# A change to a kernel

A Trainium2 kernel in raw Bass. Each change is traced through the code before it is run; then its result is given, and at the end why.

## The inputs

From the reference program:

~~~python
D_MODEL = 1024
BATCH = 1
SEQ = 256
DEPTH = 2
D_MIX = D_MODEL
CONV_DIM = D_MIX // 2
CONV_GROUPS = 8
CONV_WIDTH = 31
GLA_HEADS = 4
GLA_VAL_DIM = D_MIX // 2
GLA_HEAD_V = GLA_VAL_DIM // GLA_HEADS
GLA_KEY_DIM = GLA_VAL_DIM // 2
GLA_HEAD_K = GLA_KEY_DIM // GLA_HEADS
GATE_RANK = 16
GATE_TAU = 16.0
GLA_CHUNK = 64
IN_COLS = 2 * CONV_DIM + 2 * GLA_KEY_DIM + 2 * GLA_VAL_DIM + GATE_RANK
MEM_LEN = 256
X_HEADS = 4
X_HEAD_DIM = D_MODEL // X_HEADS
D_FF = int(math.ceil(8 * D_MODEL / 3 / 256) * 256)
DEEPNORM_ALPHA = (2 * DEPTH) ** 0.25
DEEPNORM_BETA = (8 * DEPTH) ** -0.25
LN_EPS = 1e-5
GRID_W = 64
CTX_LEN = 256
N_MIXERS = 2
N_MLA_LAYERS = (DEPTH + N_MIXERS - 1) // N_MIXERS
N_POOL_LAYERS = DEPTH // N_MIXERS
MLA_HEADS = 8
QK_NOPE_DIM = 128
QK_ROPE_DIM = 64
V_HEAD_DIM = 128
Q_LORA_RANK = 384
KV_LORA_RANK = 256
MLA_IN_DIM = Q_LORA_RANK + KV_LORA_RANK + QK_ROPE_DIM
ROPE_THETA = 10000.0
Q_BLOCK = 128
POOL_WINDOWS = (2, 4, 8, 16)
N_POOL_GROUPS = 4
def setup_inputs(seed=0):
    out = dict(first_inputs(seed))
    for name, value in second_inputs(seed + 1).items():
        if name != "x":
            out[name + "_2"] = value
    return out
def setup_inputs(seed=0):
    import zlib
    import numpy as np
    out = dict(_drawn_inputs(seed))
    spreads = {}
    factors = {'b_a': 8.0,
     'conv_b': 4.563,
     'conv_ln_g': 6.587,
     'conv_ln_b': 7.6,
     'gla_norm_g': 7.462,
     'ctx_2': 6.357,
     'c_ctx_2': 3.205,
     'b_mod_2': 3.349,
     'mla_q_norm_2': 8.0,
     'mla_kv_norm_2': 8.0,
     'mla_w_uq_2': 4.354,
     'pool_scale_2': 4.647}
    for name, (base, spread) in spreads.items():
        noise = np.random.default_rng([zlib.crc32(name.encode()), seed]).standard_normal(out[name].shape)
        drawn = base * np.exp(spread * noise) if base else spread * noise
        out[name] = __import__('jax').numpy.asarray(drawn.astype(out[name].dtype))
    for name, factor in factors.items():
        out[name] = (out[name] * factor).astype(out[name].dtype)
    return out
~~~

## The kernel

This version passes the check below. Parts that the changes do not touch are left out, as marked.

~~~python
from collections import deque
from contextlib import ExitStack
import numpy as np
import concourse.bass as bass
from concourse import mybir
F32 = mybir.dt.float32
U32 = mybir.dt.uint32
ALU = mybir.AluOpType
ACT = mybir.ActivationFunctionType
AX_X = mybir.AxisListType.X
P = 128
D = 1024
KD = D // P
T = 256
TT = T // P
DEPTH = 2
ALPHA = (2 * DEPTH) ** 0.25
LN_EPS, RMS_EPS = 1e-5, 1e-6
# ... lines 19 to 21 left out
GF = GH * GK // P
# ... lines 23 to 25 left out
FF = 2816
KF = FF // P
MH, NOPE, ROPE, VD = 8, 128, 64, 128
QL, KVL = 384, 256
GROUPS, WINDOWS = 4, (2, 4, 8, 16)
PH, NK, TOPK = 8, 128, 16
NEXP = NK * NK
PANEL = KD * 4 * P
SLOTS = 4
AHEAD = 2
NBANK = 4
NEG = -3.0e38
# ... lines 38 to 46 stand in the diff
            + [("pq", 0), ("pk", 0), ("pq", 1), ("pq", 2), ("pq", 3)])
NPANELS = DEPTH * len(A_PANELS) + len(B_PANELS) + len(C_PANELS)
A_TILES = ([("xk", i) for i in range(4)] + [("glu", i) for i in range(8)] + [("qk", i) for i in range(4)]
# ... lines 50 to 63 left out
           + [("pt", 14), ("pt", 15)] + [("wo", i) for i in range(8)] + PEER_TILES)
C_TILES = ([("out", i) for i in range(4)] + [("pin", i) for i in range(8)] + [("grp", i) for i in range(8)] + [("pout", i) for i in range(8)]
# ... lines 66 to 82 stand in the diff
ARENA = 28928
LN_W = [("xc", KD * T), ("sq", KD * T), ("sd", T), ("rstd", T)]
A_MEM, A_END = columns(LN_W + [
    ("xk", KD * T), ("xv", TT * D), ("mix", KD * T),
# ... lines 87 to 93 left out
X_MEM, X_END = columns([("pad", A_SHARE), ("qx", KD * T), ("p", 8 * T), ("pt", XH * TT * T), ("ox", KD * T)])
F_MEM, F_END = columns([("pad", A_SHARE), ("sg", 4 * T), ("hid", KF * T)])
# ... lines 96 to 117 left out
class Buffers:
    def __init__(self, panel_list, landed_before=()):
        at = {"pk": panel_list.index(("pk", 0)), **{f"pq{i}": panel_list.index(("pq", i)) for i in range(1, 4)}}
        queue = deque(("near", i) for i in range(HOME))
        last, uses = {}, dict(landed_before)
        self.place, self.landed, self.after, self.panel = [], [], [], []
# ... lines 124 to 140 left out
class Ring:
# ... lines 142 to 144 left out
    def at(self, stage, i):
        n = self.order[(stage, i)]
        return n % NBANK, n // NBANK
def build_program(nc, panels, vec_a, vec_b, consts, mask_in, acts, tables, c_rows, out):
    with ExitStack() as ctx:
# ... lines 150 to 152 left out
        def sem(name):
            if name not in sems:
                sems[name] = ctx.enter_context(nc.semaphore(name))
            return sems[name]
        ring = sb("weight_ring", SLOTS * PANEL)
        xT = sb("xT", KD * T)
        memT = sb("memT", KD * T)
        ones = sb("ones", P)
        cst = sb("cst", NCONST)
        mask = sb("causal_mask", P, U32)
        va = sb("va", NVEC_A)
        vb = sb("vb", NVEC_B)
        eps = sb("eps", 3)
        modT = sb("modT", DEPTH * 96)
        small = sb("small", 144)
# ... lines 168 to 170 left out
        M = [ctx.enter_context(nc.psum_tensor(f"misc{b}", [P, 512], F32)) for b in range(4)]
        def cut(mem, name, pat=None, **kw):
            ap = arena[:, mem[name]]
            return ap.rearrange(pat, **kw) if pat else ap
        x3 = xT[:, :].rearrange("p (f t) -> p f t", f=KD)
        mem3 = memT[:, :].rearrange("p (f t) -> p f t", f=KD)
# ... lines 177 to 179 left out
        xc = cut(A_MEM, "xc", "p (f t) -> p f t", f=KD)
        sq = cut(A_MEM, "sq", "p (f t) -> p f t", f=KD)
        sd, rstd = cut(A_MEM, "sd"), cut(A_MEM, "rstd")
        def vcol(tensor, table, name, i=0):
            c = table[name].start + i
            return tensor[:, c:c + 1]
        def panels_landed(n, ahead=AHEAD):
            return 16 * (n // SLOTS + (n % SLOTS >= ahead))
# ... lines 188 to 190 left out
            def panel(self, stage, i):
                while self.list[self.n][0] == "mod":
                    self.n += 1
                assert self.list[self.n] == (stage, i), (self.list[self.n], stage, i)
                n, self.n = self.n, self.n + 1
                if n >= self.ahead:
                    self.pe.wait_ge(sem(f"panel_landed{n % SLOTS}"), panels_landed(n, self.ahead))
                return ring[:, (n % SLOTS) * PANEL:(n % SLOTS + 1) * PANEL]
# ... lines 199 to 205 left out
            def feature_tiles(self, w, stage, first, count, K, rhs, N, ready=None):
                for j in range(count):
                    bank = self.bank(stage, first + j)
                    for k in range(K):
                        c = (j * K + k) * P
                        if ready and j == 0:
                            ready(k)
                        ins = nc.tensor.matmul(bank[:, 0:N], w[:, c:c + P], rhs[:, k, 0:N],
                                               start=(k == 0), stop=(k == K - 1))
                    self.filled(ins, stage, first + j)
# ... lines 216 to 258 left out
        def norm_act(act, ln, n, dst, tensor, table, g, b, off=0, func=ACT.Identity, between=None):
# ... lines 260 to 271 left out
        centre_sum, shift_sum, square_sum = M[0][:, 0:T], M[1][:, 0:T], M[3][:, T:2 * T]
        def centre(f):
            nc.vector.scalar_tensor_tensor(out=xc[:, f, :], in0=centre_sum, scalar=-1.0 / (4 * P), in1=x3[:, f, :],
                                           op0=ALU.mult, op1=ALU.add).then_inc(sem("norm_centred"), 1)
        def half_sum_pe(pe, nth):
            pe.wait_ge(sem("norm_half"), 3 * nth + 3)
            nc.tensor.matmul(centre_sum, ones[:, :], rstd, start=True, stop=True).then_inc(sem("norm_centre"), 1)
        def last_sums_pe(pe, nth):
            pe.wait_ge(sem("norm_tail"), 2 * nth + 2)
            nc.tensor.matmul(shift_sum, ones[:, :], sd, start=True, stop=False)
            pe.wait_ge(sem("norm_squares"), 6 * nth + 6)
            nc.tensor.matmul(square_sum, ones[:, :], sq[:, 0, :], start=True, stop=False)
            pe.wait_ge(sem("norm_centred"), KD * nth + KD)
            nc.tensor.matmul(shift_sum, ones[:, :], xc[:, KD - 1, :], start=False, stop=True
                             ).then_inc(sem("norm_shift"), 1)
            pe.wait_ge(sem("norm_sq"), KD * nth + KD)
            nc.tensor.matmul(square_sum, ones[:, :], sq[:, KD - 1, :], start=False, stop=True
                             ).then_inc(sem("norm_square"), 1)
        def statistics_dve(dve, nth, f, x_made):
            def add_square(g):
                dve.wait_ge(sem("norm_sq"), KD * nth + g + 1)
                if g > 1:
                    dve.wait_ge(sem("norm_squares"), 6 * nth + g - 1)
# ... lines 295 to 297 left out
            if f == 1:
                nc.vector.tensor_tensor(rstd, x3[:, 0, :], x3[:, 1, :], ALU.add).then_inc(sem("norm_half"), 1)
            if f in (2, 3):
                dve.wait_ge(sem("norm_half"), 3 * nth + f - 1)
                nc.vector.tensor_tensor(rstd, rstd, x3[:, f, :], ALU.add).then_inc(sem("norm_half"), 1)
            if f == 4:
                dve.wait_ge(sem("norm_centre"), nth + 1)
# ... lines 305 to 308 left out
            if f == 5:
                dve.wait_ge(sem("norm_centred"), KD * nth + 6)
                nc.vector.tensor_tensor(sd, xc[:, 4, :], xc[:, 5, :], ALU.add).then_inc(sem("norm_tail"), 1)
                for g in (1, 2, 3):
                    add_square(g)
            if f == 6:
                dve.wait_ge(sem("norm_centred"), KD * nth + 7)
                dve.wait_ge(sem("norm_tail"), 2 * nth + 1)
                nc.vector.tensor_tensor(sd, sd, xc[:, 6, :], ALU.add).then_inc(sem("norm_tail"), 1)
                for g in (4, 5, 6):
                    add_square(g)
        def squares_act(act, nth):
            for f in range(KD):
                act.wait_ge(sem("norm_centred"), KD * nth + f + 1)
                nc.scalar.activation(sq[:, f, :], xc[:, f, :], ACT.Square).then_inc(sem("norm_sq"), 1)
        def apply_dve(dve, nth, summed=None):
# ... lines 325 to 327 left out
            dve.wait_ge(sem("norm_shift_sq"), nth + 1)
            for f in range(2):
                shift(f)
            if summed is not None:
                dve.wait_ge(sem("norm_square"), summed + 1)
# ... lines 333 to 336 left out
            dve.wait_ge(sem("norm_sd"), nth + 1)
            nc.vector.reciprocal(rstd, sd).then_inc(sem("norm_rstd"), 1)
            dve.wait_ge(sem("norm_rstd"), nth + 1)
            for f in range(KD):
                if f >= 4:
# ... lines 342 to 348 stand in the diff
            act.wait_ge(sem("norm_variance"), nth + 1)
# ... lines 350 to 357 stand in the diff
            nc.scalar.activation(eps[:, 2:3], eps[:, 0:1], ACT.Sqrt)
        class Reader:
# ... lines 360 to 365 left out
            def free(self, ins, stage, i):
                ins.then_inc(sem(f"bank_read{self.tiles.at(stage, i)[0]}"), 1)
            def read_wait(self, stage, i):
                b, use = self.tiles.at(stage, i)
                self.eng.wait_ge(sem(f"bank_read{b}"), use + 1)
        def stream(sp, panel_list, tiles, base, following, beside=None, ahead=AHEAD):
            rd, n = Reader(sp, tiles), len(panel_list)
            def wait_used(stage, i):
                if stage == "mod":
                    sp.wait_ge(sem("mod_summed"), i + 1)
                else:
                    rd.full(*LAST_TILE.get((stage, i), (stage, 4 * i + 3)))
            def load(j, slot, landed):
                sp.dma_start(ring[:, slot * PANEL:(slot + 1) * PANEL],
                             panels[bass.ds(base + j, 1)].rearrange("a p c -> (a p) c")).then_inc(sem(landed), 16)
            for j in range(ahead, n):
# ... lines 382 to 398 stand in the diff
                for name in names[part::4]:
                    eng.sem_clear(sems[name])
            with nc.Block() as block:
                @block.sync
                def _(sp):
                    clear(sp, 0)
                @block.gpsimd
                def _(pool):
                    clear(pool, 1)
                @block.vector
                def _(dve):
                    clear(dve, 2)
# ... lines 411 to 455 stand in the diff
        mix = cut(A_MEM, "mix", "p (f t) -> p f t", f=KD)
        gq, gk = (cut(A_MEM, n, "p (f t) -> p f t", f=GF) for n in ("q", "k"))
        r = cut(A_MEM, "r", "p (f t) -> p f t", f=CF)
        v = cut(A_MEM, "v", "p (a n) -> p a n", a=TT)
# ... lines 460 to 467 left out
        xk = cut(A_MEM, "xk", "p (f t) -> p f t", f=KD)
# ... lines 469 to 472 left out
        oxx = cut(X_MEM, "ox", "p (f t) -> p f t", f=KD)
        sg = cut(F_MEM, "sg", "p (f t) -> p f t", f=4)
        hid = cut(F_MEM, "hid", "p (f t) -> p f t", f=KF)
        nmax, rsum, rinv = small[:, 0:16], small[:, 16:32], small[:, 32:48]
# ... lines 477 to 500 stand in the diff
                    pe.wait_ge(sem("vec_landed"), 16)
                    for k in range(KD):
                        ins = nc.tensor.matmul(M[0][0:RANK, 0:T], w_low[:, k, :], x3[:, k, :],
# ... lines 504 to 508 left out
                        ins = nc.tensor.matmul(M[1][:, f * T:(f + 1) * T], w_a2[:, f * P:(f + 1) * P],
                                               low[0:RANK, :], start=True, stop=True)
# ... lines 511 to 517 stand in the diff
                            c = (a * GF + f) * P
                            ins = nc.tensor.transpose(M[2][:, c:c + P], gf["kd"][:, f, a * P:(a + 1) * P], ident)
# ... lines 520 to 563 left out
                    e.feature_tiles(xk1, "xk", 4, 1, KD, mem3, T)
# ... lines 565 to 568 left out
                    e.feature_tiles(xk1[:, KD * P:], "xk", 5, 1, KD, mem3, T)
# ... lines 570 to 572 left out
                    full_panel("mix", 0, mix, mixed)
                    def second_panel(stage, rhs, nth):
                        w = e.panel(stage, 1)
                        e.feature_tiles(w, stage, 4, 1, KD, rhs, T)
# ... lines 577 to 583 stand in the diff
                    full_panel("xq", 1, x3)
                    for h in range(XH):
                        for k in range(2):
                            rd.read_wait("xq", 2 * h + k)
                            rd.read_wait("xk", 2 * h + k)
# ... lines 589 to 604 left out
                    for f in range(KD):
                        rd.read_wait("pt", f // 2)
                        bank = e.bank("ox", f)
                        for m in range(TT):
                            ins = nc.tensor.matmul(bank[:, 0:T], xv[:, m, f * P:(f + 1) * P], ptx[:, f // 2, m, :],
# ... lines 610 to 632 stand in the diff
                    def keys(first, count):
                        for i in range(first, first + count):
                            ins = nc.scalar.activation(xk[:, i, :], rd.full("xk", i)[:, 0:T], ACT.Copy)
                            rd.free(ins, "xk", i)
                    def values(first, count):
                        for i in range(first, first + count):
# ... lines 639 to 647 stand in the diff
                    act.wait_ge(sem("low_filled"), 1)
                    nc.scalar.activation(low[0:RANK, :], M[0][0:RANK, 0:T], ACT.Copy).then_inc(sem("low_read"), 1)
                    for i in range(4):
                        dst = (gq if i < GF else gk)[:, i % GF, :]
# ... lines 652 to 657 stand in the diff
                                             bias=vcol(va, VEC_A, "b_a", f)).then_inc(sem("z_made"), 1)
# ... lines 659 to 661 left out
                    nc.scalar.activation(flat["za"], flat["za"], ACT.Exp, scale=-1.0).then_inc(sem("act_gate"), 1)
                    act.wait_ge(sem("act_gate"), 2)
                    nc.scalar.activation(flat["za"], flat["za"], ACT.Ln, bias=1.0).then_inc(sem("act_gate"), 1)
# ... lines 665 to 668 left out
                    nc.scalar.activation(flat["ep"], flat["bc"], ACT.Exp, scale=1.0 / 16.0).then_inc(sem("ep_made"), 1)
                    nc.scalar.activation(flat["en"], flat["bc"], ACT.Exp, scale=-1.0 / 16.0).then_inc(sem("en_made"), 1)
                    act.wait_ge(sem("bd_made"), GF)
                    nc.scalar.activation(flat["ed"], flat["ed"], ACT.Exp, scale=1.0 / 16.0).then_inc(sem("ed_made"), 1)
# ... lines 673 to 676 left out
                    nc.scalar.activation(cut(A_MEM, "kdt"), M[2][:, :], ACT.Copy).then_inc(sem("kdt_read"), 1)
                    act.wait_ge(sem("c_landed"), 16)
                    nc.scalar.activation(cut(A_MEM, "cs"), cut(A_MEM, "cs"), ACT.Silu).then_inc(sem("c_ready"), 1)
# ... lines 680 to 682 left out
                    for h in range(GH):
                        bank = rd.full("o", h)
                        nc.scalar.activation(sq[:, 4 + h, :], bank[:, 0:T], ACT.Square).then_inc(sem("osq_made"), 1)
                        ins = nc.scalar.activation(o[:, h, :], bank[:, 0:T], ACT.Copy)
                        rd.free(ins, "o", h)
                    keys(4, 1)
                    for p in range(2):
                        act.wait_ge(sem("rms_filled"), 2 * p + 2)
                        nc.scalar.activation(rs[:, 2 * p:2 * p + 2, :].rearrange("p h t -> p (h t)"), M[1 + p][:, :],
# ... lines 692 to 699 stand in the diff
                        rd.free(ins, "xq", i)
# ... lines 701 to 706 left out
                    for h in range(XH):
                        ins = nc.scalar.activation(ptx[:, h, :, :].rearrange("p m t -> p (m t)"),
# ... lines 709 to 725 stand in the diff
                def _(dve):
                    rd = Reader(dve, A_TILES)
# ... lines 728 to 740 left out
                    def conv_pair(f0):
# ... lines 742 to 744 left out
                        for j in range(TAPS):
                            if f0 and j == 12:
                                decayed()
                            for i in (f0, f0 + 1):
# ... lines 749 to 758 left out
                                    ins.then_inc(sem("conv_made"), 1)
# ... lines 760 to 772 stand in the diff
                    nc.vector.tensor_tensor(flat["z"], flat["z"], flat["za"], ALU.subtract).then_inc(sem("gate"), 1)
                    dve.wait_ge(sem("gate"), 2)
                    for f in range(GF):
                        nc.vector.tensor_tensor_scan(gf["bc"][:, f, :], cst[:, CONST["scan"]], gf["z"][:, f, :], 0.0,
# ... lines 777 to 781 left out
                    for i in range(2):
                        cs = slice(i * half, (i + 1) * half)
                        nc.vector.tensor_tensor(edc[:, cs, :],
                                                bcc[:, cs, CHUNK - 1:CHUNK].broadcast_to([P, half, CHUNK]),
                                                bcc[:, cs, :], ALU.subtract).then_inc(sem("bd_made"), 1)
# ... lines 787 to 822 left out
                    for h in range(GH):
                        dve.wait_ge(sem("o_scaled"), h + 1)
                        rd.read_wait("r", h)
                        nc.vector.scalar_tensor_tensor(out=mix[:, CF + h, :], in0=o[:, h, :],
                                                       scalar=vcol(va, VEC_A, "gla_g"), in1=r[:, h, :],
                                                       op0=ALU.mult, op1=ALU.mult).then_inc(sem("gated"), 1)
                    dve.wait_ge(sem("c_ready"), 1)
                    def modulation(i):
                        n = A_PANELS.index(("mod", i))
                        dve.wait_ge(sem(f"panel_landed{n % SLOTS}"), panels_landed(n))
                        for j in range(4):
                            w = ring[:, (n % SLOTS) * PANEL + j * D:(n % SLOTS) * PANEL + (j + 1) * D]
                            f = 4 * i + j
                            for c in ((1, 0) if f < 2 * KD else (0,)):
# ... lines 837 to 843 left out
                                else:
                                    ins = nc.vector.tensor_tensor_reduce(
# ... lines 846 to 862 stand in the diff
                        nc.vector.tensor_reduce(nmax[:, i:i + 1], bank[:, 0:T], AX_X, ALU.max, negate=True
# ... lines 864 to 869 left out
                                                ).then_inc(sem("px_made"), 1)
# ... lines 871 to 888 stand in the diff
        lng, lnb = VEC_B["ln_g"].start, VEC_B["ln_b"].start
        POST = {"g": slice(lng, lng + 32), "b": slice(lnb, lnb + 32)}
        ht = memT[:, :].rearrange("p (a n) -> p a n", a=TT)
# ... lines 892 to 1012 left out
            def beside(s):
                nonlocal w
                if s in (0, 32):
                    w = e.panel("pq", 2 + s // 32)
                if s == 40:
                    key_scores(2)
                if s < 64:
                    query(w, 8 + s // KD, s % KD)
                if s == 68:
                    key_scores(3)
                if 72 <= s < 80:
                    turned_rows(2 + (s - 72) // 4, s % 4)
                if s in (84, 88, 92, 96):
                    key_scores(4 + (s - 84) // 4)
# ... lines 1027 to 1056 left out
            def beside(s0):
                if s0 % KD == 2 and 10 <= s0 <= 66:
                    query(8 + (s0 - 10) // KD)
                if s0 == 42:
                    key_scores(2)
                if s0 == 70:
                    key_scores(3)
                if s0 in (78, 82):
                    turned_rows(2 + (s0 - 78) // 4)
                if s0 in (86, 90, 94, 98):
                    key_scores(4 + (s0 - 86) // 4)
# ... lines 1068 to 1172 left out
        with nc.Block() as block:
            @block.sync
            def _(sp):
                sp.dma_start(hh[:, :, T:2 * T], acts[2].rearrange("p (f t) -> p f t", f=KD)
                             ).then_inc(sem("ctx_landed"), 16)
                stream(sp, B_PANELS, B_TILES, DEPTH * len(A_PANELS), False)
            @block.tensor
            def _(pe):
# ... lines 1181 to 1246 left out
                for i in range(2):
                    e.feature_tiles(e.panel("wo", i), "wo", 4 * i, 4, KD, oxb, T,
                                    None if i else lambda k: pe.wait_ge(sem("ox_read"), k + 1))
                norm_pe(pe, "ln1", lambda f: pe.wait_ge(sem("res_made"), f + 1), x3, KD)
                peer_pe(e, rd)
# ... lines 1252 to 1258 stand in the diff
                    nc.scalar.activation(hh[:, f, T:2 * T], hh[:, f, T:2 * T], ACT.Identity,
                                         scale=mod_part(0, 1, f, 1), bias=mod_part(0, 0, f, 1)
                                         ).then_inc(sem("hc_made"), 1)
                for i in range(3):
                    bank = rd.full("zi", i)
                    nc.scalar.activation(sq[:, i, :], bank[:, 0:T], ACT.Square).then_inc(sem("lsq_made"), 1)
# ... lines 1265 to 1278 left out
                for i in range(16):
                    dst = qn[:, i, :] if i < MH else qr[:, i - MH, :]
# ... lines 1281 to 1283 left out
                def softmax(h):
                    for a in range(TT):
# ... lines 1286 to 1290 left out
                        ins = nc.scalar.activation(pb[:, n % 4, :], bank[:, :], ACT.Exp, scale=MSCALE,
                                                   bias=nmax[:, n:n + 1], accum_out=rsum[:, n:n + 1])
# ... lines 1293 to 1308 left out
            def _(dve):
# ... lines 1310 to 1317 left out
                for f in range(KD):
                    dve.wait_ge(sem("norm_out"), f + 1)
# ... lines 1320 to 1386 left out
            def _(pool):
                peer_pool(pool, Reader(pool, B_TILES), rows_b)
# ... lines 1389 to 1415 left out
        PAD = max(WINDOWS) // 2
# ... lines 1417 to 1423 left out
        with nc.Block() as block:
            @block.sync
            def _(sp):
                stream(sp, C_PANELS, C_TILES, DEPTH * len(A_PANELS) + len(B_PANELS), False, ahead=0)
                sp.wait_ge(sem("ln3_out"), KD)
                sp.dma_start(out, xT[:, :]).then_inc(sem("out_written"), 16)
                sp.wait_ge(sem("out_written"), 16)
            @block.gpsimd
            def _(pool):
                nc.gpsimd.memset(zp[:, :, 0:PAD], 0.0).then_inc(sem("pad_set"), 1)
                nc.gpsimd.memset(zp[:, :, PAD + T:], 0.0).then_inc(sem("pad_set"), 1)
                peer_pool(pool, Reader(pool, C_TILES), rows_c)
# ... lines 1436 to 1470 left out
            def _(act):
                rd = Reader(act, C_TILES)
                out_act(act, rd, "out", 0, "gated")
                norm_act(act, "ln1", KD, x3, vb, POST, "g", "b", off=KD)
                act.wait_ge(sem("ln1_out"), KD)
                for f in range(0, KD, 2):
                    nc.scalar.activation(hc3[:, f, :], x3[:, f, :], ACT.Identity, scale=mod_part(1, 1, f),
                                         bias=mod_part(1, 0, f)).then_inc(sem("even_made"), 1)
                for f in range(KD):
                    rd.free(nc.scalar.activation(zp[:, f, PAD:PAD + T], rd.full("pin", f)[:, 0:T], ACT.Copy), "pin", f)
                for f in range(KD):
                    rd.free(nc.scalar.activation(yg[:, f, :], rd.full("grp", f)[:, 0:T], ACT.Copy,
                                                 scale=vcol(vb, VEC_B, "pool_scale", f)), "grp", f)
                gated_act(act, rd, "pout", 1, 2)
                norm_act(act, "ln2", KD, x3, vb, POST, "g", "b", off=2 * KD)
                peer_act(act, rd)
                out_act(act, rd, "end", 1, "gated2")
                norm_act(act, "ln3", KD, x3, vb, POST, "g", "b", off=3 * KD)
            @block.vector
            def _(dve):
# ... lines 1491 to 1500 left out
                for g, w in enumerate(WINDOWS):
# ... lines 1502 to 1504 left out
                    dst, other = s1, s2
                    while size < w:
# ... lines 1507 to 1511 left out
                        src, dst, other, size = dst, other, dst, 2 * size
                    at = PAD - w // 2
# ... lines 1514 to 1530 left out
def by_partition(v):
    return np.moveaxis(v.reshape(*v.shape[:-1], -1, P), -1, 0).reshape(P, -1)
def feature_panel(w, tiles):
    k = w.shape[0] // P
    parts = [w[:, c].reshape(k, P, P).transpose(1, 0, 2).reshape(P, -1) for c in tiles]
    return pad(np.concatenate(parts, axis=1))
def token_panel(w):
    return pad(w.reshape(-1, P, w.shape[1]).transpose(1, 0, 2).reshape(P, -1))
def pad(w):
    return np.pad(w, ((0, 0), (0, PANEL - w.shape[1])))
def tile(i):
    return slice(i * P, (i + 1) * P)
def lay_out(a):
    panels = []
    cuts = np.cumsum([0, CONV, CONV, GH * GK, GH * GK, GH * GV, GH * GV, RANK])
    for l in range(DEPTH):
# ... lines 1547 to 1552 stand in the diff
            "qk": lambda i: feature_panel(np.concatenate([q, k], axis=1), [tile(j) for j in range(4)]),
            "v": lambda i: token_panel(v),
            "r": lambda i: feature_panel(r, [tile(j) for j in range(4)]),
            "xk": lambda i: feature_panel(wk, [tile(4 * i + j) for j in range(4)]),
# ... lines 1557 to 1563 stand in the diff
        panels += [made[s](i) for s, i in A_PANELS]
    wz, wu, wkv = a["mla_w_in_2"][0], a["mla_w_uq_2"][0], a["mla_w_ukv_2"][0]
# ... lines 1566 to 1586 left out
    made = {
        "pin": four(a["pool_w_in_2"][0]), "pout": four(a["pool_w_out_2"][0]),
        "grp": lambda i: pad(np.concatenate([feature_panel(grp[j // 2], [tile(j % 2)])[:, :2 * P] for j in range(8)],
# ... lines 1590 to 1603 stand in the diff
    acts = np.stack([feature_major(a["x"][0]), feature_major(a["mem"][0]), feature_major(a["ctx_2"][0])])
    return {"panels": np.stack(panels), "vec_a": vec_a, "vec_b": vec_b, "consts": shape_constants(),
            "mask": causal_mask(), "acts": acts,
            "tables": np.concatenate([a["peer_u_2"], a["peer_v_2"]], axis=2).reshape(DEPTH * NEXP, 2 * D),
            "c_rows": np.tile(np.concatenate([a["c_2"][0], a["c_ctx_2"]]), (P, 1))}
# ... lines 1609 to 1623 left out
    return np.concatenate([np.eye(P, dtype=np.float32), cos, sin, scan, iota, inv], axis=1).astype(np.float32)
# ... lines 1625 to 1634 left out
~~~

## The check

Each version is built for the chip and then run in the instruction-level simulator with its race detector on. The run must end, and the outputs must be finite and agree with the reference within bounds. A version can fail by a data race, a semaphore race, a deadlock, NaN or inf, wrong values, a read of memory that it has not written, or a refusal by the build. The simulator fills memory that was never written with NaN and refuses most reads of bytes that still belong to an earlier tile.

## Change 1, to the kernel above

~~~diff
--- before.py
+++ after.py
@@ -38,9 +38,11 @@
 A_PANELS = [("xk", 0), ("glu", 0), ("glu", 1), ("qk", 0), ("v", 0), ("r", 0), ("xv", 0), ("xv", 1), ("xk", 1),
             ("mix", 0), ("mix", 1), ("xq", 0), ("xq", 1), ("mod", 0), ("xo", 0), ("xo", 1)]
 for i in range(11):
-    A_PANELS += [("fi", i)] + ([("mod", 1 + i)] if i < 8 else [])
-for i in range(8):
-    A_PANELS += [("fo", i)] + ([("mod", 9 + i // 2)] if i in (0, 2, 4) else [])
+    A_PANELS += [("fi", i), ("mod", 1 + i)]
+FO_CHUNKS = 4 * KD
+FO_PANELS = -(-KD * KF // FO_CHUNKS)
+A_PANELS += [("fo", i) for i in range(FO_PANELS)]
+assert len(A_PANELS) % SLOTS == 0
 B_PANELS = ([("zi", 0), ("zi", 1), ("uq", 0), ("uq", 1), ("ukv", 0), ("wo", 0), ("wo", 1)]
             + [("pq", 0), ("pk", 0), ("pq", 1), ("pq", 2), ("pq", 3)])
 C_PANELS = ([("pin", 0), ("pin", 1), ("grp", 0), ("pout", 0), ("pout", 1)]
@@ -66,17 +68,17 @@
            + PEER_TILES + [("end", i) for i in range(4)])
 LAST_TILE = {("v", 0): ("v", 1), ("xv", 0): ("xv", 1), ("xv", 1): ("xv", 3), ("zi", 1): ("zi", 6), ("uq", 0): ("uq", 7),
              ("uq", 1): ("uq", 15), ("ukv", 0): ("vm", 7), ("grp", 0): ("grp", 7), ("pk", 0): ("ps", 7),
-             **{("fo", i): ("fo", i) for i in range(8)}}
+             **{("fo", i): ("fo", min(((i + 1) * FO_CHUNKS - 1) // KF, KD - 1)) for i in range(FO_PANELS)}}
 def columns(widths):
     at, out = 0, {}
     for name, w in widths:
         out[name] = slice(at, at + w)
         at += w
     return out, at
-VEC_A, NVEC_A = columns([("before_g", 8), ("before_b", 8), ("ln1_g", 8), ("ln1_b", 8), ("ln2_g", 8), ("ln2_b", 8),
+VEC_A, NVEC_A = columns([("ln1_g", 8), ("ln1_b", 8), ("ln2_g", 8), ("ln2_b", 8),
                          ("conv_w", CF * TAPS), ("conv_b", CF), ("cln_g", CF), ("cln_b", CF), ("gla_g", 1),
                          ("b_a", GF), ("w_low", KD * RANK), ("w_a2", GH * GK), ("b_mod", 48)])
-VEC_B, NVEC_B = columns([("before_g", 8), ("before_b", 8), ("ln_g", 32), ("ln_b", 32),
+VEC_B, NVEC_B = columns([("before_g", 24), ("before_b", 24), ("ln_g", 32), ("ln_b", 32),
                          ("q_norm", 3), ("kv_norm", 2), ("pool_scale", 8)])
 CONST, NCONST = columns([("ident", P), ("cos", 2 * T), ("sin", 2 * T), ("scan", T), ("iota", TOPK),
                          ("invcnt", GROUPS * T)])
@@ -342,7 +344,7 @@
                     shift(f)
                 dve.wait_ge(sem("norm_shifted"), KD * nth + f + 1)
                 nc.vector.tensor_tensor(xc[:, f, :], xc[:, f, :], rstd, ALU.mult).then_inc(sem("norm_scaled"), 1)
-        def apply_act(act, nth, tensor, table, g, b, summed=None, beside=None):
+        def apply_act(act, nth, tensor, table, g, b, summed=None, beside=None, off=0):
             if summed is not None:
                 act.wait_ge(sem("norm_shift"), summed + 1)
             nc.scalar.activation(rstd, shift_sum, ACT.Square, scale=1.0 / D).then_inc(sem("norm_shift_sq"), 1)
@@ -350,8 +352,8 @@
             nc.scalar.activation(sd, sd, ACT.Sqrt, bias=eps[:, 0:1]).then_inc(sem("norm_sd"), 1)
             for f in range(KD):
                 act.wait_ge(sem("norm_scaled"), KD * nth + f + 1)
-                nc.scalar.activation(x3[:, f, :], xc[:, f, :], ACT.Identity, scale=vcol(tensor, table, g, f),
-                                     bias=vcol(tensor, table, b, f)).then_inc(sem("norm_out"), 1)
+                nc.scalar.activation(x3[:, f, :], xc[:, f, :], ACT.Identity, scale=vcol(tensor, table, g, off + f),
+                                     bias=vcol(tensor, table, b, off + f)).then_inc(sem("norm_out"), 1)
                 if beside:
                     beside(f)
         def sqrt_table():
@@ -382,17 +384,13 @@
                 if j >= SLOTS:
                     wait_used(*panel_list[j - SLOTS])
                 load(j, j % SLOTS, f"panel_landed{j % SLOTS}")
-                if beside and j == SLOTS - 1:
-                    beside()
+                if beside:
+                    beside(j)
             if following:
                 for j in range(AHEAD):
                     wait_used(*panel_list[max(i for i in range(n) if i % SLOTS == j)])
                     load(n + j, j, "next_landed")
                 sp.wait_ge(sem("next_landed"), 16 * AHEAD)
-        def first_panels(sp, base):
-            for j in range(AHEAD):
-                sp.dma_start(ring[:, j * PANEL:(j + 1) * PANEL], panels[base + j]).then_inc(sem("next_landed"), 16)
-            sp.wait_ge(sem("next_landed"), 16 * AHEAD)
         def clear_semaphores():
             names = [name for name in sems if not name.startswith("row_landed")]
             def clear(eng, part):
@@ -411,45 +409,6 @@
                 @block.scalar
                 def _(act):
                     clear(act, 3)
-        with nc.Block() as block:
-            @block.sync
-            def _(sp):
-                sp.dma_start(xT[:, :], acts[0]).then_inc(sem("x_landed"), 16)
-                sp.dma_start(memT[:, :], acts[1]).then_inc(sem("mem_landed"), 16)
-                sp.dma_start(vb[:, :], vec_b).then_inc(sem("vec_landed"), 16)
-                first_panels(sp, 0)
-                sp.wait_ge(sem("mem_landed"), 16)
-                sp.wait_ge(sem("vec_landed"), 16)
-            @block.gpsimd
-            def _(pool):
-                nc.gpsimd.memset(ones[:, :], 1.0).then_inc(sem("ones_set"), 1)
-                nc.gpsimd.memset(eps[:, 0:1], LN_EPS).then_inc(sem("eps_set"), 1)
-                nc.gpsimd.memset(eps[:, 1:2], RMS_EPS).then_inc(sem("eps_set"), 1)
-                nc.gpsimd.memset(small[:, 48:144], 0.0)
-            @block.tensor
-            def _(pe):
-                pe.wait_ge(sem("ones_set"), 1)
-                pe.wait_ge(sem("x_landed"), 16)
-                for f in range(4):
-                    ins = nc.tensor.matmul(centre_sum, ones[:, :], x3[:, f, :], start=(f == 0), stop=(f == 3))
-                ins.then_inc(sem("norm_centre"), 1)
-                for f in range(KD):
-                    pe.wait_ge(sem("norm_sq"), f + 1)
-                    nc.tensor.matmul(square_sum, ones[:, :], sq[:, f, :], start=(f == 0), stop=(f == KD - 1))
-                for f in range(4, KD):
-                    nc.tensor.matmul(shift_sum, ones[:, :], xc[:, f, :], start=(f == 4), stop=(f == KD - 1))
-            @block.vector
-            def _(dve):
-                dve.wait_ge(sem("x_landed"), 16)
-                dve.wait_ge(sem("norm_centre"), 1)
-                for f in range(KD):
-                    centre(f)
-            @block.scalar
-            def _(act):
-                act.wait_ge(sem("eps_set"), 2)
-                sqrt_table()
-                squares_act(act, 0)
-        clear_semaphores()
         glu = cut(A_MEM, "glu", "p (f t) -> p f t", f=CF)
         sig = cut(A_MEM, "sig", "p (f t) -> p f t", f=4)
         cy = cut(A_MEM, "cy", "p (f t) -> p f t", f=CF)
@@ -477,24 +436,41 @@
         conv_w = va[:, VEC_A["conv_w"]].rearrange("p (f j) -> p f j", f=CF)
         w_low = va[:, VEC_A["w_low"]].rearrange("p (k n) -> p k n", k=KD)
         w_a2 = va[0:RANK, VEC_A["w_a2"]]
-        with nc.Fori(0, DEPTH) as layer:
+        for layer in range(DEPTH):
+            first = layer == 0
+            head = 1 if first else 0
             with nc.Block() as block:
                 @block.sync
                 def _(sp):
-                    sp.dma_start(va[:, :], vec_a[bass.ds(layer, 1)].rearrange("a p c -> (a p) c")
-                                 ).then_inc(sem("vec_landed"), 16)
-                    sp.dma_start(cst[:, :], consts).then_inc(sem("const_landed"), 16)
-                    sp.dma_start(mask[:, :], mask_in).then_inc(sem("const_landed"), 16)
-                    def conditions():
-                        sp.dma_start(cut(A_MEM, "cs"), c_rows).then_inc(sem("c_landed"), 16)
-                    stream(sp, A_PANELS, A_TILES, layer * len(A_PANELS), True, conditions)
+                    def others(j):
+                        if first and j == 0:
+                            sp.dma_start(memT[:, :], acts[1]).then_inc(sem("mem_landed"), 16)
+                            sp.dma_start(vb[:, :], vec_b).then_inc(sem("vecb_landed"), 16)
+                        if j == 2:
+                            sp.dma_start(va[:, :], vec_a[layer]).then_inc(sem("vec_landed"), 16)
+                        if j == 3:
+                            if first:
+                                sp.dma_start(cst[:, :], consts).then_inc(sem("const_landed"), 16)
+                                sp.dma_start(mask[:, :], mask_in).then_inc(sem("const_landed"), 16)
+                            sp.dma_start(cut(A_MEM, "cs"), c_rows).then_inc(sem("c_landed"), 16)
+                    if first:
+                        sp.dma_start(xT[:, :], acts[0]).then_inc(sem("x_landed"), 16)
+                    stream(sp, A_PANELS, A_TILES, layer * len(A_PANELS), True, others, 0 if first else AHEAD)
                 @block.tensor
                 def _(pe):
-                    e = PE(pe, A_PANELS, A_TILES)
+                    e = PE(pe, A_PANELS, A_TILES, 0 if first else AHEAD)
                     rd = Reader(pe, A_TILES)
                     def full_panel(stage, i, rhs, ready=None):
                         e.feature_tiles(e.panel(stage, i), stage, 4 * i, 4, KD, rhs, T, ready)
-                    full_panel("xk", 0, mem3)
+                    if first:
+                        pe.wait_ge(sem("ones_set"), 1)
+                        half_sum_pe(pe, 0)
+                        pe.wait_ge(sem("mem_landed"), 16)
+                    w = e.panel("xk", 0)
+                    e.feature_tiles(w, "xk", 0, 1, KD, mem3, T)
+                    if first:
+                        last_sums_pe(pe, 0)
+                    e.feature_tiles(w[:, KD * P:], "xk", 1, 3, KD, mem3, T)
                     e.four_tiles(e.panel("glu", 0), "glu", 0, KD, x3, T,
                                  lambda k: pe.wait_ge(sem("norm_out"), k + 1))
                     full_panel("glu", 1, x3)
@@ -511,7 +487,8 @@
                     ins.then_inc(sem("z_filled"), 1)
                     e.token_tiles(e.panel("v", 0), "v", 0, TT, KD, x3)
                     full_panel("r", 0, x3)
-                    pe.wait_ge(sem("const_landed"), 32)
+                    if first:
+                        pe.wait_ge(sem("const_landed"), 32)
                     pe.wait_ge(sem("kd_made"), 1)
                     for a in range(TT):
                         for f in range(GF):
@@ -577,7 +554,7 @@
                         half_sum_pe(pe, nth)
                         e.feature_tiles(w[:, KD * P:], stage, 5, 3, KD, rhs, T)
                         last_sums_pe(pe, nth)
-                    second_panel("mix", mix, 0)
+                    second_panel("mix", mix, head)
                     e.feature_tiles(xk1[:, 2 * KD * P:], "xk", 6, 2, KD, mem3, T)
                     e.four_tiles(e.panel("xq", 0), "xq", 0, KD, x3, T,
                                  lambda k: pe.wait_ge(sem("norm_out"), KD + k + 1))
@@ -610,23 +587,26 @@
                                                    start=(m == 0), stop=(m == TT - 1))
                         e.filled(ins, "ox", f)
                     full_panel("xo", 0, oxx, lambda k: rd.read_wait("ox", k))
-                    second_panel("xo", oxx, 1)
+                    second_panel("xo", oxx, head + 1)
                     e.four_tiles(e.panel("fi", 0), "fi", 0, KD, x3, T,
                                  lambda k: pe.wait_ge(sem("norm_out"), 2 * KD + k + 1))
                     for i in range(1, 11):
                         full_panel("fi", i, x3)
                     for i in range(KD):
-                        w = e.panel("fo", i)
                         bank = e.bank("fo", i)
                         for k in range(KF):
+                            c = i * KF + k
+                            if c % FO_CHUNKS == 0:
+                                w = e.panel("fo", c // FO_CHUNKS)
                             if i == 0:
                                 rd.read_wait("fi", 2 * k + 1)
-                            ins = nc.tensor.matmul(bank[:, 0:T], w[:, k * P:(k + 1) * P], hid[:, k, :],
+                            at = c % FO_CHUNKS * P
+                            ins = nc.tensor.matmul(bank[:, 0:T], w[:, at:at + P], hid[:, k, :],
                                                    start=(k == 0), stop=(k == KF - 1))
                         e.filled(ins, "fo", i)
                         if i == 4:
-                            half_sum_pe(pe, 2)
-                    last_sums_pe(pe, 2)
+                            half_sum_pe(pe, head + 2)
+                    last_sums_pe(pe, head + 2)
                 @block.scalar
                 def _(act):
                     rd = Reader(act, A_TILES)
@@ -639,9 +619,14 @@
                             ins = nc.scalar.activation(xv[:, i % 2, (i // 2) * 512:(i // 2 + 1) * 512],
                                                        rd.full("xv", i)[:, :], ACT.Copy)
                             rd.free(ins, "xv", i)
-                    act.wait_ge(sem("vec_landed"), 16)
-                    apply_act(act, 0, va, VEC_A, "before_g", "before_b")
-                    keys(0, 4)
+                    if first:
+                        act.wait_ge(sem("eps_set"), 2)
+                        sqrt_table()
+                        squares_act(act, 0)
+                        act.wait_ge(sem("vecb_landed"), 16)
+                    apply_act(act, 0, vb, VEC_B, "before_g", "before_b", 0 if first else None,
+                              lambda f: keys(f // 3, 1) if f in (2, 5) else None, KD * layer)
+                    keys(2, 2)
                     for i in range(CF):
                         ins = nc.scalar.activation(sig[:, i, :], rd.full("glu", 2 * i)[:, 0:T], ACT.Sigmoid)
                         rd.free(ins, "glu", 2 * i)
@@ -652,6 +637,7 @@
                         ins = nc.scalar.activation(dst, rd.full("qk", i)[:, 0:T], ACT.Copy,
                                                    scale=GK ** -0.5 if i < GF else 1.0)
                         rd.free(ins, "qk", i)
+                    act.wait_ge(sem("vec_landed"), 16)
                     act.wait_ge(sem("z_filled"), 1)
                     for f in range(GF):
                         nc.scalar.activation(gf["z"][:, f, :], M[1][:, f * T:(f + 1) * T], ACT.Identity,
@@ -692,8 +678,8 @@
                                              ACT.Sqrt, scale=1.0 / GV, bias=eps[:, 0:1]).then_inc(sem("rms_sd"), 1)
                     keys(5, 1)
                     values(3, 1)
-                    squares_act(act, 0)
-                    apply_act(act, 1, va, VEC_A, "ln1_g", "ln1_b", 0, lambda f: keys(6 + f // 4, 1) if f in (3, 7) else None)
+                    squares_act(act, head)
+                    apply_act(act, 1, va, VEC_A, "ln1_g", "ln1_b", head, lambda f: keys(6 + f // 4, 1) if f in (3, 7) else None)
                     for i in range(KD):
                         ins = nc.scalar.activation(qx[:, i, :], rd.full("xq", i)[:, 0:T], ACT.Copy,
                                                    scale=(D // XH) ** -0.5)
@@ -709,17 +695,22 @@
                                                    rd.full("pt", h)[:, :], ACT.Copy)
                         rd.free(ins, "pt", h)
                     sqrt_table()
-                    squares_act(act, 1)
-                    apply_act(act, 2, va, VEC_A, "ln2_g", "ln2_b", 1)
+                    squares_act(act, head + 1)
+                    apply_act(act, 2, va, VEC_A, "ln2_g", "ln2_b", head + 1)
                     for i in range(KF):
                         if i >= 4:
                             rd.read_wait("fi", 2 * i - 7)
                         ins = nc.scalar.activation(sg[:, i % 4, :], rd.full("fi", 2 * i)[:, 0:T], ACT.Silu)
                         rd.free(ins, "fi", 2 * i)
                     sqrt_table()
-                    squares_act(act, 2)
+                    squares_act(act, head + 2)
                 @block.gpsimd
                 def _(pool):
+                    if first:
+                        nc.gpsimd.memset(ones[:, :], 1.0).then_inc(sem("ones_set"), 1)
+                        nc.gpsimd.memset(eps[:, 0:1], LN_EPS).then_inc(sem("eps_set"), 1)
+                        nc.gpsimd.memset(eps[:, 1:2], RMS_EPS).then_inc(sem("eps_set"), 1)
+                        nc.gpsimd.memset(small[:, 48:144], 0.0).then_inc(sem("small_set"), 1)
                     nc.gpsimd.memset(glu[:, :, 0:TAPS - 1], 0.0).then_inc(sem("pad_set"), 1)
                     nc.gpsimd.memset(cut(A_MEM, "att"), 0.0).then_inc(sem("att_zeroed"), 1)
                 @block.vector
@@ -760,13 +751,19 @@
                                 else:
                                     ins.then_inc(sem("tap_added"), 1)
                         conv_steps -= 2
-                    apply_dve(dve, 0)
+                    if first:
+                        dve.wait_ge(sem("x_landed"), 16)
+                        for f in range(KD):
+                            statistics_dve(dve, 0, f, lambda g: None)
+                    apply_dve(dve, 0, 0 if first else None)
                     dve.wait_ge(sem("vec_landed"), 16)
                     dve.wait_ge(sem("pad_set"), 1)
                     for i in range(CF):
                         glu_tile(i)
                     conv_pair(0)
-                    dve.wait_ge(sem("const_landed"), 32)
+                    if first:
+                        dve.wait_ge(sem("const_landed"), 32)
+                        dve.wait_ge(sem("small_set"), 1)
                     dve.wait_ge(sem("act_gate"), 3)
                     nc.vector.tensor_scalar(flat["z"], flat["z"], 0.0, None, ALU.min).then_inc(sem("gate"), 1)
                     dve.wait_ge(sem("gate"), 1)
@@ -846,17 +843,15 @@
                                         out=w, in0=w, in1=cond[:, 0, :], scale=1.0, scalar=0.0,
                                         op0=ALU.mult, op1=ALU.add, accum_out=mod_sum[:, f, 0:1])
                         ins.then_inc(sem("mod_summed"), 1)
-                    def residual(stage, nth, extra=None):
+                    def residual(stage, nth):
                         for f in range(KD):
                             bank = rd.full(stage, f)
                             ins = nc.vector.scalar_tensor_tensor(out=x3[:, f, :], in0=x3[:, f, :], scalar=ALPHA,
                                                                  in1=bank[:, 0:T], op0=ALU.mult, op1=ALU.add)
                             rd.free(ins, stage, f)
                             statistics_dve(dve, nth, f, lambda g: rd.read_wait(stage, g))
-                            if extra and f in extra:
-                                modulation(extra[f])
-                    residual("mix", 0)
-                    apply_dve(dve, 1, 0)
+                    residual("mix", head)
+                    apply_dve(dve, 1, head)
                     modulation(0)
                     for i in range(8):
                         bank = rd.full("sc", i)
@@ -871,18 +866,18 @@
                     for f in range(KD):
                         ins = nc.vector.tensor_copy(oxx[:, f, :], rd.full("ox", f)[:, 0:T])
                         rd.free(ins, "ox", f)
-                    residual("xo", 1)
-                    apply_dve(dve, 2, 1)
+                    residual("xo", head + 1)
+                    apply_dve(dve, 2, head + 1)
                     for i in range(KF):
                         rd.read_wait("fi", 2 * i)
                         ins = nc.vector.tensor_tensor(hid[:, i, :], rd.full("fi", 2 * i + 1)[:, 0:T], sg[:, i % 4, :],
                                                       ALU.mult)
                         rd.free(ins, "fi", 2 * i + 1)
-                        if i % 2 and i // 2 < 8:
+                        if i % 2:
                             modulation(1 + i // 2)
-                    residual("fo", 2, {0: 9, 2: 10, 4: 11})
+                    residual("fo", head + 2)
                     dve.wait_ge(sem("mod_summed"), 12)
-                    dst = modT[:, bass.ds(layer * 96, 96)].rearrange("p (j c) -> p j c", c=2)
+                    dst = modT[:, layer * 96:(layer + 1) * 96].rearrange("p (j c) -> p j c", c=2)
                     nc.vector.tensor_tensor(dst, mod_sum,
                                             va[:, VEC_A["b_mod"]].unsqueeze(2).broadcast_to([P, 48, 2]), ALU.add)
             clear_semaphores()
@@ -1252,7 +1247,7 @@
             @block.scalar
             def _(act):
                 rd = Reader(act, B_TILES)
-                apply_act(act, 0, vb, VEC_B, "before_g", "before_b")
+                apply_act(act, 0, vb, VEC_B, "before_g", "before_b", off=2 * KD)
                 act.wait_ge(sem("mod_ready"), 1)
                 act.wait_ge(sem("ctx_landed"), 16)
                 for f in range(KD):
@@ -1547,6 +1542,8 @@
         w = a["w_in"][l]
         c_a, c_g, q, k, v, r, _ = (w[:, cuts[i]:cuts[i + 1]] for i in range(7))
         wi, wk, wm = a["w_ffn_in"][l], a["w_xkv"][l], a["w_mod_2"][l]
+        fo_all = a["w_ffn_out"][l].reshape(KF, P, KD, P).transpose(1, 2, 0, 3).reshape(P, -1)
+        fo_all = np.pad(fo_all, ((0, 0), (0, FO_PANELS * PANEL - fo_all.shape[1])))
         made = {
             "glu": lambda i: feature_panel(np.concatenate([x[:, tile(j)] for j in (2 * i, 2 * i + 1) for x in (c_g, c_a)],
                                                           axis=1), [tile(j) for j in range(4)]),
@@ -1557,7 +1554,7 @@
             "xv": lambda i: token_panel(wk[:, D + 512 * i:D + 512 * (i + 1)]),
             "mod": lambda i: wm[:, 512 * i:512 * (i + 1)].T.reshape(4, P, D).transpose(1, 0, 2).reshape(P, -1),
             "fi": lambda i: feature_panel(wi, [tile(c) for j in (2 * i, 2 * i + 1) for c in (j, KF + j)]),
-            "fo": lambda i: feature_panel(a["w_ffn_out"][l], [tile(i)]),
+            "fo": lambda i: fo_all[:, i * PANEL:(i + 1) * PANEL],
             **{s: (lambda w: lambda i: feature_panel(w, [tile(4 * i + j) for j in range(4)]))(a[n][l])
                for s, n in (("mix", "w_mix_out"), ("xq", "w_xq"), ("xo", "w_xo"))},
         }
@@ -1590,14 +1587,13 @@
                                             axis=1)), **peer(1)}
     panels += [made[s](i) for s, i in C_PANELS]
     vec_a = np.stack([np.concatenate(
-        [by_partition(v) for v in ((a["ln3_g"][l - 1], a["ln3_b"][l - 1]) if l else (a["ln0_g"], a["ln0_b"]))]
-        + [by_partition(a[n][l]) for n in ("ln1_g", "ln1_b", "ln2_g", "ln2_b")]
+        [by_partition(a[n][l]) for n in ("ln1_g", "ln1_b", "ln2_g", "ln2_b")]
         + [a["conv_w"][l].T.reshape(CF, P, TAPS).transpose(1, 0, 2).reshape(P, -1)]
         + [by_partition(a[n][l]) for n in ("conv_b", "conv_ln_g", "conv_ln_b", "gla_norm_g", "b_a")]
         + [a["w_in"][l][:, cuts[6]:].reshape(KD, P, RANK).transpose(1, 0, 2).reshape(P, -1)]
         + [np.pad(a["w_a2"][l], ((0, P - RANK), (0, 0)))]
         + [by_partition(a["b_mod_2"][l])], axis=1) for l in range(DEPTH)])
-    vec_b = np.concatenate([by_partition(a["ln3_g"][-1]), by_partition(a["ln3_b"][-1]),
+    vec_b = np.concatenate([by_partition(a["ln0_g"]), by_partition(a["ln3_g"]), by_partition(a["ln0_b"]), by_partition(a["ln3_b"]),
                             by_partition(a["ln_g_2"]), by_partition(a["ln_b_2"]),
                             by_partition(a["mla_q_norm_2"][0]), by_partition(a["mla_kv_norm_2"][0]),
                             by_partition(a["pool_scale_2"][0])], axis=1)
~~~

### Trace

1. The hunks, in order.
 - `A_PANELS`: one "mod" panel after each "fi", and "fo" packed into `FO_PANELS`.
 - `LAST_TILE` for fo; `VEC_A` loses the before norm, and `VEC_B` holds 24 columns each of `before_g` and `before_b`.
 - `apply_act` gets `off`; `stream` calls `beside(j)` on every trip; `first_panels` and the opening block are removed.
 - `Fori` becomes a Python loop with `first` and `head`. SP loads mem, vb, va, consts and cs inside `others`, and layer 0 streams with `ahead` 0.
 - PE, ACT, Pool and DVE take over the first norm on layer 0, with new semaphores `vecb_landed` and `small_set`.
 - Norm indices shift by `head`; the fo matmuls walk chunks; `residual` loses `extra`.
 - Block B's first norm uses `off=2*KD`; the host layouts of fo, `vec_a` and `vec_b` follow.

2. Panel list. Indices 0 to 15 are xk0, glu0, glu1, qk0, v0, r0, xv0, xv1, xk1, mix0, mix1, xq0, xq1, mod0, xo0, xo1. So mod0 is 13. Then fi i sits at 16+2i and mod 1+i at 17+2i, up to mod11 at 37. `FO_CHUNKS` is 32 and `FO_PANELS` is ceil(176/32) = 6, at 38 to 43. The length is 44, and 44 % 4 = 0, so the assert holds.

3. fo walk. Tile 0 uses chunks 0 to 21 of panel 0. Tile 1 uses 22 to 43 and fetches panel 1 at c=32. The last tile ends at chunk 175, in panel 5 (160 to 191). `LAST_TILE` gives 31//22 = 1 for panel 0 and min(191//22, 7) = 7 for panel 5; both are the tiles that finish those panels. On the host, `reshape(KF, P, KD, P).transpose(1, 2, 0, 3)` orders columns by tile, then k, matching `c = i * KF + k`. Panel 41 reuses the slot of 37, which is mod11, and waits for `mod_summed` 12. DVE issues modulation(11) at i=21, before the fo residual, so no cycle forms.

4. First norm on layer 0. DVE waits `x_landed` 16 and runs `statistics_dve(dve, 0, f, ...)`. PE waits `ones_set`, then `norm_half` 3 inside `half_sum_pe(pe, 0)`, then mem, xk tile 0, and `last_sums_pe(pe, 0)`, which needs `norm_tail` 2, `norm_squares` 6, `norm_centred` 8 and `norm_sq` 8. ACT supplies the squares before it waits on `norm_shift` 1. Could `keys` inside `apply_act` block? At f=2 it needs xk 0, which PE fills before the last sums; at f=5 it needs xk 1, which PE fills right after them and which needs nothing from the norm's output. The glu tiles wait for bank reads of xk 2 and 3, which ACT makes after the norm. The order closes.

5. Norm counts. Layer 0 computes statistics 0, 1, 2, 3 and applies 0, 1, 2 with `summed` 0, 1, 2. Layer 1 computes 0, 1, 2 and applies 0 with None, then 1 and 2 with 0 and 1. Layer 0's fourth sums remain in PSUM across the barrier and the semaphore clear, so None is right for layer 1.

6. Moved loads. vb is read after `vecb_landed` 16. va is loaded at j=2 in both layers (layer 1 starts at j=2). PE waits `vec_landed` before `w_low`, ACT before the `b_a` bias, and DVE before the conv. The block end separates layer 0's read of `b_mod` from the reload. cst and mask land once; both printed waits are under `if first`. `small[:, 48:144]` is zeroed by Pool, and DVE waits `small_set` 1 before the gates. The waits of the removed block are each replaced.

7. Offsets. `vec_b` lays out ln0, ln3[0], ln3[1], so offsets 0, 8 and 16 are right for layer 0, layer 1 and block B.

8. Panel semaphores with `ahead` 0. On layer 0, `for j in range(ahead, n)` now loads panels 0 and 1 through `panel_landed0` and `panel_landed1`; formerly these two came through `next_landed`. Each panel n in slots 0 and 1 therefore raises its semaphore to 16*(n//4 + 1) in layer 0, and to 16*(n//4) in layer 1. PE passes `self.ahead` to `panels_landed(n, self.ahead)`: panel 4 waits 32 in layer 0, which is correct.

9. Who else waits on those semaphores? DVE does, in the unchanged `modulation`: `dve.wait_ge(sem(f"panel_landed{n % SLOTS}"), panels_landed(n))`. The default there is `ahead=AHEAD`, which is 2. For mod0, n=13, slot 1: `16 * (13 // 4 + (1 >= 2))` = 48. On layer 0, panels 1, 5 and 9 already make 48; panel 13 makes 64. So the wait passes once panel 9 (mix0) has landed, not panel 13.

10. Is panel 13's landing ordered before that read some other way? SP issues it after `wait_used("mix", 0)`, that is, after mix tile 3 is filled. DVE reaches `modulation(0)` after the mix residual and `apply_dve(dve, 1, head)`, later in time but with no wait on that DMA. PE skips "mod" panels in `e.panel`, so nothing PE signals carries it either. No wait that DVE has passed, directly or through PE, reaches a later panel's landing on another semaphore either. The printed lines give no other edge.

11. The same with the rest. mod1 is 17, slot 1: wait 64 against 80 needed. mod2 is 19, slot 3: `3 >= 2` gives 80, correct. mod3 is 21, slot 1: 80 against 96. Every odd-numbered mod up to 11, together with mod0, is short on layer 0. The access also writes: `out=w, in0=w` overwrites the ring slot in place, so DVE's read and write both meet the DMA write of `load`. Layer 1 has `ahead` 2, where the counts agree.

12. Is the fault better called a semaphore race? Increments of `panel_landed1` are serial, since panel n+4 is issued only after panel n was consumed. For the short wait at 48, that value comes only from panel 9's full landing. The threshold is stable but names the wrong panel, so what is unordered is the memory access itself. With lucky timing the values may be right, but the race detector looks at ordering. A consequence: `mod_summed` could rise early and let SP reload a slot whose DMA is still in flight, also a memory conflict.

13. Weighing. Norms, fo packing, vectors and constants close. The unconditional fault is DVE's mod0 read of ring slot 1 on layer 0 with no wait on its DMA, first met after the mix norm. The forecast is a data race between the panel load and the modulation's reduce.

Verdict before the run: it fails with a data race (chance of passing: 4 in 100).

### Result

The version failed with a data race.

~~~text
RaceCondition: Single-core race (core 0)
READ(weight_ring) without proper synchronization with prior op WRITE(weight_ring) that updates panel_landed1 to 64, but this READ only waited on panel_landed1 >= 48. The prior op is SDMA packets on HWDGE queue of SP (qSPDynamicHW) engines 0,1,2,3,4,5,6,7,8,9,10,11,12,13,14,15 (#20 on engine 0).
Prior Instruction I-82 :  SP DMACopy wait:S[bank_filled2]>=10 out=[dt.float32@weight_ring_set+4096:[[16384, 128], [1, 4096]]] in=[dt.float32@panels_set+6815744:[[4096, 128], [1, 4096]]] queue=qSPDynamicHW mode=Copy oob_is_err=True cce_op=AluOpType.bypass single_packet=False ant_dge_precooked=True  update:S[panel_landed1]+=16
Current Instruction I-2413 : DVE TENSOR_TENSOR_REDUCE wait:S[panel_landed1]>=48 out=[dt.float32@arena_set+27768:[[28928, 128], [1, 1024]], dt.float32@small_set+49:[[144, 128], [1, 1]]] in=[dt.float32@weight_ring_set+4096:[[16384, 128], [1, 1024]], dt.float32@arena_set+26744:[[28928, 128], [1, 1024]], 0, 1] isa_opcode=174 verify=True op_name=TENSOR_TENSOR_REDUCE rd1_en=True subdim=0 shape=CustomDveShape.TTSS imm2=0.0 row=1 perf_max=0 stateful=False 
~~~

## Trying a fix

Steps 9 to 11 found this. I-82 writes panel 13 (`panels_set+6815744` is 13*128*4096) into slot 1, raising `panel_landed1` to 64; I-2413 in `modulation` waits for 48. The repair must give `panels_landed(n)` the layer's own `ahead`, as PE does.

~~~diff
--- before.py
+++ after.py
@@ -827,5 +827,5 @@
                     def modulation(i):
                         n = A_PANELS.index(("mod", i))
-                        dve.wait_ge(sem(f"panel_landed{n % SLOTS}"), panels_landed(n))
+                        dve.wait_ge(sem(f"panel_landed{n % SLOTS}"), panels_landed(n, 0 if first else AHEAD))
                         for j in range(4):
                             w = ring[:, (n % SLOTS) * PANEL + j * D:(n % SLOTS) * PANEL + (j + 1) * D]
~~~

On layer 0 the wait for panel 13 becomes 16*(3+1) = 64, and every odd slot-1 mod panel follows likewise; layer 1 keeps its counts. SP issues panel 13 after mix tile 3 and never waits on its own modulation first, so no cycle forms. Panel 17 still follows `mod_summed` 1. The remaining risk is another fault hidden behind this one, perhaps in a left-out line; the norm, vector and fo hand-overs look closed. Chance of passing: 90 in 100.

The patched version passed the check.

The run confirms that `panels_landed(n, 0 if first else AHEAD)` ends the reported race and that nothing else in the check was hidden behind it; the patched version was not run on a chip. The patch cures the fault: each `modulation` now waits for its own panel, with no overlap that was safe and no part of the change given up.

## Why change 1 failed

A count on a ring semaphore names a panel only if producer and consumer agree on which first panels raise it. `panels_landed` keeps that agreement in `ahead`, whose default fits only loads that start at `AHEAD`. Before the change, `first_panels` and the loads under `if following` brought the first panels of slots 0 and 1 in on `next_landed`, so the default count fitted `modulation` in both layers. The Trainium skill's DMA page adds that only the full 16 means all data landed. A chip has no other printed order here and could use stale slot bytes.

The trace in hindsight. The forecast was right, and step 9 decided it; step 11's recount of the later mod panels holds too. The result bears out step 10: the checker found no other edge. Step 12 names the right kind of fault for mod0, but "Increments of `panel_landed1` are serial" goes too far for the later panels: there "consumed" means `mod_summed`, which in the failing version could rise before the panel had landed. In the patched version the wait comes first, so they are serial. Step 4's claim about glu tiles waiting on bank reads rests on left-out lines.

To carry over. When a change alters which loads raise a semaphore, recompute the threshold of every consumer that waits on it, including those on another engine that take the lead count from a default argument.
